# A change to a kernel

A Trainium2 kernel in raw Bass for eight cores. Each change is traced through the code before it is run; then its result is given, and at the end why.

## The inputs

From the reference program:

~~~python
D_MODEL = 1024
BATCH = 1
SEQ = 1024
DEPTH = 1
HEAD_DIM = 64
N_Q_HEADS = 8
N_KV_HEADS = 2
GROUP = N_Q_HEADS // N_KV_HEADS
WINDOW = 128
BLOCK = 128
ATTN_WIDTH = N_Q_HEADS * HEAD_DIM
KV_WIDTH = N_KV_HEADS * HEAD_DIM
CONV_WIDTH_CH = 512
CONV_TAPS = 3
MIX_WIDTH = ATTN_WIDTH + CONV_WIDTH_CH
IN_WIDTH = ATTN_WIDTH + 2 * KV_WIDTH + 3 * CONV_WIDTH_CH
D_FF = 2816
EPS = 1e-6
NEG_INF = -1e30
kernel_name = "hybrid_swa_sink_shortconv_convffn"
_drawn_inputs = setup_inputs
def setup_inputs(seed: int = 0) -> dict:
    key = jax.random.key(seed)
    ks = jax.random.split(key, 16)
    f = jnp.float32
    L = DEPTH
    def gain(k, n):
        return jnp.ones((L, n), f) + 0.05 * jax.random.normal(k, (L, n), f)
    return {
        "x": jax.random.normal(ks[0], (BATCH, SEQ, D_MODEL), f),
        "attn_norm_w": gain(ks[1], D_MODEL),
        "w_in": jax.random.normal(ks[2], (L, D_MODEL, IN_WIDTH), f) * D_MODEL ** -0.5,
        "q_norm_w": gain(ks[3], HEAD_DIM),
        "k_norm_w": gain(ks[4], HEAD_DIM),
        "sinks": 0.5 * jax.random.normal(ks[5], (L, N_Q_HEADS), f),
        "conv_mix_w": jax.random.normal(ks[6], (L, CONV_TAPS, CONV_WIDTH_CH), f) * CONV_TAPS ** -0.5,
        "attn_out_norm_w": gain(ks[7], ATTN_WIDTH),
        "conv_out_norm_w": gain(ks[8], CONV_WIDTH_CH),
        "w_out": jax.random.normal(ks[9], (L, MIX_WIDTH, D_MODEL), f) * MIX_WIDTH ** -0.5,
        "ffn_norm_w": gain(ks[10], D_MODEL),
        "w_up": jax.random.normal(ks[11], (L, D_MODEL, 2 * D_FF), f) * D_MODEL ** -0.5,
        "ffn_conv_w": jax.random.normal(ks[12], (L, CONV_TAPS, 2 * D_FF), f) * CONV_TAPS ** -0.5,
        "w_down": jax.random.normal(ks[13], (L, D_FF, D_MODEL), f) * D_FF ** -0.5,
    }
def setup_inputs(seed=0):
    import zlib
    import numpy as np
    out = dict(_drawn_inputs(seed))
    spreads = {}
    factors = {'sinks': 8.0}
    for name, (base, spread) in spreads.items():
        noise = np.random.default_rng([zlib.crc32(name.encode()), seed]).standard_normal(out[name].shape)
        drawn = base * np.exp(spread * noise) if base else spread * noise
        out[name] = __import__('jax').numpy.asarray(drawn.astype(out[name].dtype))
    for name, factor in factors.items():
        out[name] = (out[name] * factor).astype(out[name].dtype)
    return out
~~~

## The kernel

This version passes the check below. Parts that the changes do not touch are left out, as marked.

~~~python
import numpy as np
import concourse.bass as bass
from concourse import mybir
from contextlib import ExitStack
P = 128
CORES = 8
F32 = mybir.dt.float32
F32R = mybir.dt.float32r
ALU = mybir.AluOpType
ACT = mybir.ActivationFunctionType
D = 1024
SEQ = 1024
OWN = SEQ // CORES
HD = 64
NQ = 8
NKV = 2
GROUP = NQ // NKV
WINDOW = 128
CONV = 512
FF = 2816
TAPS = 3
EPS = 1e-6
NEG = -1e30
KT = D // P
NC = CONV // P
NF = FF // P
LOOK = TAPS - 1
FW = OWN + LOOK
CW = OWN + 2 * LOOK
BACK = LOOK + WINDOW - 1
KW = OWN + BACK
F0 = KW - FW
C0 = KW - CW
G_X = 0
G_F = G_X + KT
G_Q = G_F + KT
G_K = G_Q + 1
G_A = G_K + 1
G_C = G_A + GROUP
T_MIX = G_C + NC
T_FF = T_MIX + NC * TAPS
SINK = T_FF + 2 * NF * TAPS
SINK_H = SINK + NQ
NCOEF = SINK_H + NKV
IDENT = 0
MASK = IDENT + P
MASK_H = MASK + 2 * P
NCONST = MASK_H + BACK
TILE_K, TILE_V, TILE_Q, TILE_C = 0, 1, 2, 2 + GROUP
N_IN = TILE_C + 3 * NC
N_OUT = KT
TILE_OUT = N_IN
TILE_UP = TILE_OUT + N_OUT
CHUNK = 2 * KT * P
SLOTS = 8
OUT_PARTS = [slice(0, 512), slice(512, 768), slice(768, D)]
LAG = 2
RING = LAG + 2
def chunk_order():
    order = [("tiles", t) for t in range(0, TILE_UP, 2)]
    for i in range(NF // 2):
        order += [("tiles", TILE_UP + 4 * i), ("tiles", TILE_UP + 4 * i + 2), ("down", 2 * i)]
    return order
ORDER = chunk_order()
CHUNK_OF = {key: n for n, key in enumerate(ORDER)}
def build(nc):
    x_in_d = nc.dram_tensor("x_cols", (P, KT, KW), F32, kind="ExternalInput").ap()
    coef_d = nc.dram_tensor("coef", (P, NCOEF), F32, kind="ExternalInput").ap()
    const_d = nc.dram_tensor("const", (P, NCONST), F32, kind="ExternalInput").ap()
    w_d = nc.dram_tensor("weights", (len(ORDER), P, CHUNK), F32, kind="ExternalInput").ap()
    out_d = nc.dram_tensor("out_rows", (OWN, D), F32, kind="ExternalOutput").ap()
    with ExitStack() as ctx:
        def sem(name):
            return ctx.enter_context(nc.semaphore(name))
        def sbuf(name, shape, dt=F32):
            return ctx.enter_context(nc.sbuf_tensor(name, shape, dt))
        ring = [sbuf(f"ring{i}", [P, CHUNK]) for i in range(SLOTS)]
        coef = sbuf("coef_sb", [P, NCOEF])
        const = sbuf("const_sb", [P, NCONST])
        ones = sbuf("ones", [P, P])
        head_ones = sbuf("head_ones", [P, P])
        eps = sbuf("eps", [P, 1])
        q_gain = sbuf("q_gain", [P, 1])
        xT = sbuf("xT", [P, KT, KW])
        xg = sbuf("xg", [P, KT, KW])
        xsq = sbuf("xsq", [P, KT, KW])
        x_sum = sbuf("x_sum", [P, KW])
        ln_x = sbuf("ln_x", [P, KW])
        r_x = sbuf("r_x", [P, KW])
        r_xx = sbuf("r_xx", [P, KW])
        k_raw = sbuf("k_raw", [P, KW])
        k_sq = sbuf("k_sq", [P, KW])
        vT = sbuf("vT", [P, KW])
        v_tok = sbuf("v_tok", [P, 3, P])
        q_raw = sbuf("q_raw", [P, GROUP, FW])
        q_sq = sbuf("q_sq", [P, GROUP, FW])
        ln_k = sbuf("ln_k", [P, KW])
        r_k = sbuf("r_k", [P, KW])
        ln_q = sbuf("ln_q", [P, GROUP, FW])
        r_q = sbuf("r_q", [P, GROUP, FW])
        kn = sbuf("kn", [P, KW])
        qn = sbuf("qn", [P, GROUP, FW])
        qn_h = sbuf("qn_h", [P, LOOK * GROUP])
        prob = sbuf("prob", [P, NQ, 2 * P])
        probT = sbuf("probT", [P, 4, GROUP * P])
        mx = sbuf("mx", [P, NQ])
        top = sbuf("top", [P, NQ])
        negm = sbuf("negm", [P, NQ])
# ... lines 109 to 113 left out
        HR = LOOK * GROUP
# ... lines 115 to 138 left out
        x1 = sbuf("x1", [P, KT, FW])
        x1g = sbuf("x1g", [P, KT, FW])
# ... lines 141 to 143 left out
        r_f = sbuf("r_f", [P, FW])
        z = sbuf("z", [P, 2, FW])
        acc_g = sbuf("acc_g", [P, 2, OWN])
        acc_u = sbuf("acc_u", [P, 2, OWN])
        silu_g = sbuf("silu_g", [P, 2, OWN])
        gated = sbuf("gated", [P, 2, OWN])
        act_hi = sbuf("act_hi", [P, RING, OWN], F32R)
        act_lo = sbuf("act_lo", [P, RING, OWN], F32R)
        wd_hi = sbuf("wd_hi", [P, RING, D], F32R)
        wd_lo = sbuf("wd_lo", [P, RING, D], F32R)
        out_sb = prob[:, :, :].rearrange("p h s -> p (h s)")[:, 0:D]
        ident = const[:, IDENT:IDENT + P]
        bank = [ctx.enter_context(nc.psum_tensor(f"bank{i}", [P, 512], F32)) for i in range(8)]
        PROJ = bank[0:3]
        SC = bank[3:7]
        MISC = bank[7]
        PV = [SC[0], SC[2]]
        OUT_BANK = [3, 4, 7, 0, 1, 2, 3, 4]
        UP = bank[0:5]
        SUM_F = bank[5]
        DOWN = bank[6:8]
        TURNED_UP = 4
        TURNED = [UP[(2 * NF - 1 - TURNED_UP) % len(UP)], SUM_F]
        slot_in = [sem(f"slot_in{i}") for i in range(SLOTS)]
        k_tile_in = [sem(f"k_tile_in{i}") for i in range(2)]
        x_in = [sem(f"x_in{i}") for i in range(KT // 2)]
# ... lines 170 to 182 left out
        tile_done = sem("tile_done")
# ... lines 184 to 214 left out
        mix_conv_out = sem("mix_conv_out")
        x1_out = sem("x1_out")
        x1_gained = sem("x1_gained")
        x1_squared = sem("x1_squared")
        x1_added = sem("x1_added")
        x1_summed = sem("x1_summed")
        x1_ln = sem("x1_ln")
        x1_rms = sem("x1_rms")
        z_out = sem("z_out")
        ff_chain = sem("ff_chain")
        silu_out = sem("silu_out")
        gated_out = sem("gated_out")
        act_hi_out = sem("act_hi_out")
        act_lo_out = sem("act_lo_out")
        wd_hi_out = sem("wd_hi_out")
        wd_lo_out = sem("wd_lo_out")
        down_done = sem("down_done")
        out_done = sem("out_done")
        x1_turned = sem("x1_turned")
        residual_out = sem("residual_out")
        out_copied = [sem(f"out_copied{n}") for n in range(len(OUT_PARTS))]
        def col(c):
            return coef[:, c:c + 1]
        def loaded(key):
            n = CHUNK_OF[key]
            return ring[n % SLOTS], slot_in[n % SLOTS], 16 * (n // SLOTS + 1)
        def conv_tile(j, part):
            return TILE_C + 3 * j + part
        block = ctx.enter_context(nc.Block())
        @block.sync
        def _(sp):
            quarter = CHUNK // 4
            for i in range(2):
                sp.dma_start(xT[:, 4 * i:4 * i + 2, :], x_in_d[:, 4 * i:4 * i + 2, :]).then_inc(x_in[2 * i], 16)
                part = slice(i * quarter, (i + 1) * quarter)
                sp.dma_start(ring[0][:, part], w_d[0][:, part]).then_inc(k_tile_in[i], 16)
            sp.dma_start(ring[0][:, 2 * quarter:CHUNK], w_d[0][:, 2 * quarter:CHUNK]).then_inc(slot_in[0], 16)
            sp.dma_start(const[:, :], const_d).then_inc(const_in, 16)
            for n in range(1, len(ORDER)):
                if n >= SLOTS:
                    kind, first = ORDER[n - SLOTS]
                    if kind == "tiles":
                        sp.wait_ge(tile_done, first + 2)
                    else:
                        sp.wait_ge(wd_hi_out, first + 2)
                        sp.wait_ge(wd_lo_out, first + 2)
                sp.dma_start(ring[n % SLOTS][:, :], w_d[n]).then_inc(slot_in[n % SLOTS], 16)
            for n in (1, 2):
                sp.wait_ge(out_copied[n], 1)
                sp.dma_start(out_d[:, OUT_PARTS[n]], out_sb[:, OUT_PARTS[n]]).then_inc(out_stored, 16)
            sp.wait_ge(out_stored, 16 * len(OUT_PARTS))
        @block.gpsimd
        def _(pool):
            pool.memset(eps[:, :], EPS)
            pool.memset(head_ones[:, :], 0.0).then_inc(set_up, 1)
            pool.wait_ge(set_up, 1)
            for h in range(2):
                pool.memset(head_ones[HD * h:HD * (h + 1), HD * h:HD * (h + 1)], 1.0).then_inc(set_up, 1)
            def add_attn_squares(g):
                pool.wait_ge(attn_squared, g + 1)
                pool.tensor_tensor(a_pair[:, g, :], a_sq[:, 2 * g, :], a_sq[:, 2 * g + 1, :], ALU.add).then_inc(attn_added, 1)
            for j in range(1, NC):
                if j == NC - 2:
                    for g in range(2):
                        add_attn_squares(g)
                pool.wait_ge(y_squared, j + 1)
                if j >= 2:
                    pool.wait_ge(y_added, j - 1)
                before = y_sq[:, 0, :] if j == 1 else y_sum[:, :]
                pool.tensor_tensor(y_sum[:, :], before, y_sq[:, j, :], ALU.add).then_inc(y_added, 1)
            for m in range(KT):
                pool.wait_ge(x1_out, m + 1)
                pool.tensor_tensor(x1_sq[:, m, :], x1[:, m, :], x1[:, m, :], ALU.mult).then_inc(x1_squared, 1)
                if m == 0:
                    continue
                pool.wait_ge(x1_squared, m + 1)
                if m >= 2:
                    pool.wait_ge(x1_added, m - 1)
                before = x1_sq[:, 0, :] if m == 1 else x1_sum[:, :]
                pool.tensor_tensor(x1_sum[:, :], before, x1_sq[:, m, :], ALU.add).then_inc(x1_added, 1)
            for f in range(NF):
                src, _, _ = loaded(("down", f - f % 2))
                pool.wait_ge(wd_hi_out, f + 1)
                pool.tensor_tensor(wd_lo[:, f % RING, :], src[:, (f % 2) * D:(f % 2 + 1) * D],
                                  wd_hi[:, f % RING, :].bitcast(F32), ALU.subtract).then_inc(wd_lo_out, 1)
        @block.scalar
        def _(act):
            act.dma_start(coef[:, :], coef_d).then_inc(coef_in, 16)
# ... lines 303 to 305 left out
            def rsqrt_ln(dst, total, width, done):
                act.activation(dst, total, ACT.Ln, bias=eps[:, 0:1], scale=1.0 / width).then_inc(done, 1)
            def rsqrt_exp(dst, ln, done):
                act.activation(dst, ln, ACT.Exp, scale=-0.5).then_inc(done, 1)
# ... lines 310 to 335 left out
            def probT_copy(f):
                act.wait_ge(prob_turned, f + 1)
                act.activation(probT[:, f, :], SC[f][:, :], ACT.Copy).then_inc(probT_out, 1)
# ... lines 339 to 358 left out
            def attn_copy(g):
                act.wait_ge(pv_done[g], 1)
                act.activation(aT[:, 2 * g:2 * g + 2, LOOK:FW], PV[g][:, 0:2 * P].rearrange("p (j t) -> p j t", t=OWN),
                               ACT.Copy).then_inc(attn_out, 1)
            def attn_square(g):
                act.wait_ge(attn_out, g + 2)
                act.activation(a_sq[:, 2 * g:2 * g + 2, :], aT[:, 2 * g:2 * g + 2, :], ACT.Square).then_inc(attn_squared, 1)
# ... lines 366 to 375 left out
            rsqrt_ln(ln_a[:, :], SC[1][:, 0:FW], NQ * HD, attn_ln)
            act.wait_ge(attn_ln, 1)
            rsqrt_exp(r_a[:, :], ln_a[:, :], attn_rms)
            act.wait_ge(conv_chain, 5 * NC)
            act.activation(y_sq[:, NC - 1, :], y[:, NC - 1, :], ACT.Square).then_inc(y_squared, 1)
            act.wait_ge(y_summed, 1)
            rsqrt_ln(ln_c[:, :], SC[3][:, 0:FW], CONV, y_ln)
            act.wait_ge(y_ln, 1)
            rsqrt_exp(r_c[:, :], ln_c[:, :], y_rms)
            for m in range(KT):
                act.wait_ge(x1_out, m + 1)
                act.activation(x1g[:, m, :], x1[:, m, :], ACT.Copy, scale=col(G_F + m)).then_inc(x1_gained, 1)
            act.wait_ge(x1_summed, 1)
            rsqrt_ln(ln_f[:, :], SUM_F[:, 0:FW], D, x1_ln)
            act.wait_ge(x1_ln, 1)
            rsqrt_exp(r_f[:, :], ln_f[:, :], x1_rms)
            def round_down(f):
                src, came, value = loaded(("down", f - f % 2))
                act.wait_ge(came, value)
                if f >= RING:
                    act.wait_ge(down_done, f - RING + 1)
                act.activation(wd_hi[:, f % RING, :], src[:, (f % 2) * D:(f % 2 + 1) * D],
                               ACT.Copy).then_inc(wd_hi_out, 1)
            round_down(0)
            for f in range(NF):
                if f < NF - 1:
                    round_down(f + 1)
                act.wait_ge(ff_chain, 6 * f + 3)
                if f >= 2:
                    act.wait_ge(gated_out, f - 1)
                act.activation(silu_g[:, f % 2, :], acc_g[:, f % 2, :], ACT.Silu).then_inc(silu_out, 1)
                act.wait_ge(gated_out, f + 1)
                act.activation(act_hi[:, f % RING, :], gated[:, f % 2, :], ACT.Copy).then_inc(act_hi_out, 1)
            for n in range(2):
                act.wait_ge(x1_turned, n + 1)
                act.activation(out_sb[:, n * 512:(n + 1) * 512], TURNED[n][:, :], ACT.Copy).then_inc(residual_out, 1)
            act.wait_ge(out_copied[0], 1)
            act.dma_start(out_d[:, OUT_PARTS[0]], out_sb[:, OUT_PARTS[0]]).then_inc(out_stored, 16)
        @block.tensor
        def _(pe):
            def product(out, key, t, rhs, first=0, last=KT, before=None):
                w, came, value = loaded(key)
                in_parts = key == ("tiles", 0) and t == 0
                if not in_parts:
                    pe.wait_ge(came, value)
                for k in range(first, last):
                    if in_parts and k % (KT // 2) == 0:
                        pe.wait_ge(k_tile_in[k // (KT // 2)], 16)
                    if before:
                        before(k)
                    mm = pe.matmul(out, w[:, (t * KT + k) * P:(t * KT + k + 1) * P], rhs(k),
                                   start=k == 0, stop=k == KT - 1)
                return mm
            def project(n, between=None):
                start = F0 if TILE_Q <= n < TILE_C or (n >= TILE_C and (n - TILE_C) % 3 == 2) else \
                    C0 if n >= TILE_C else 0
                if n >= 3:
                    pe.wait_ge(proj_read, n - 2)
                def before(k):
                    if n == 0:
                        pe.wait_ge(x_gained, k + 1)
                    if between:
                        between(k)
                product(PROJ[n % 3][:, 0:KW - start], ("tiles", n - n % 2), n % 2,
                        lambda k: xg[:, k, start:KW], before=before).then_inc(tile_done, 1)
            def turn(g):
                pe.wait_ge(divided, g + 1)
                for s in range(2):
                    for i in range(4):
                        mm = pe.transpose(SC[2 * g + s][:, i * P:(i + 1) * P],
                                          prob[:, 4 * g + i, s * P:(s + 1) * P], ident)
                    mm.then_inc(prob_turned, 1)
            def attend(g):
                pe.wait_ge(probT_out, 2 * g + 2)
                for s in range(2):
                    for kv in range(NKV):
                        rows = slice(HD * kv, HD * (kv + 1))
                        mm = pe.matmul(PV[g][rows, 0:2 * P], v_tok[:, 1 + s, rows],
                                       probT[:, 2 * g + s, 2 * kv * P:2 * (kv + 1) * P], start=s == 0, stop=s == 1)
                mm.then_inc(pv_done[g], 1)
# ... lines 456 to 459 left out
            def sum_squares(k):
                if k == 1:
                    pe.wait_ge(x_added, KT // 2)
                    pe.matmul(MISC[:, 0:KW], ones[:, :], x_sum[:, :], start=True, stop=True).then_inc(x_summed, 1)
# ... lines 464 to 493 left out
            def score_back(kv):
                rows = slice(HD * kv, HD * (kv + 1))
                pe.matmul(MISC[0:HR, kv * BACK:(kv + 1) * BACK], qn_h[rows, :], kn[rows, 0:BACK],
                          start=True, stop=True).then_inc(scores_done, 1)
            def score_other_back(k):
                if k == 2:
                    pe.wait_ge(scores_done, 3)
                    score_back(1)
# ... lines 502 to 532 left out
            def mixer(m, first, last):
                return product(bank[OUT_BANK[m]][:, 0:FW], ("tiles", TILE_OUT + m - m % 2), m % 2,
                               lambda k: mix[:, k, :], first, last)
            AHEAD = 6
# ... lines 537 to 547 left out
            for m in range(AHEAD, KT):
                pe.wait_ge(x1_out, m - AHEAD + 1)
                mixer(m, 0, KT).then_inc(tile_done, 1)
            def up(n):
                if n >= len(UP):
                    pe.wait_ge(z_out, n - len(UP) + 1)
                def gained(k):
                    if n == 0:
                        pe.wait_ge(x1_gained, k + 1 if k < KT - 1 else KT)
                if n == 0:
                    pe.wait_ge(x1_out, AHEAD)
                product(UP[n % len(UP)][:, 0:FW], ("tiles", TILE_UP + n - n % 2), n % 2, lambda k: x1g[:, k, :],
                        before=gained).then_inc(tile_done, 1)
            def down(f, halves=(0, 1)):
                pe.wait_ge(act_lo_out, f + 1)
                pe.wait_ge(wd_lo_out, f + 1)
                r = f % RING
                for n in halves:
                    cols = slice(n * 512, (n + 1) * 512)
                    for i, (a, w) in enumerate(((act_hi, wd_hi), (act_hi, wd_lo), (act_lo, wd_hi))):
                        mm = pe.matmul(DOWN[n][:, :], a[:, r, :], w[:, r, cols], start=f == 0 and i == 0,
                                       stop=f == NF - 1 and i == 2)
                    if f == NF - 1:
                        mm.then_inc(out_done, 1)
                    elif n == 1:
                        mm.then_inc(down_done, 1)
            def turn_mixed():
                for n in range(2):
                    if n == 0:
                        pe.wait_ge(z_out, 2 * NF - TURNED_UP)
                    for i in range(KT // 2):
                        mm = pe.transpose(TURNED[n][:, i * P:(i + 1) * P], x1[:, KT // 2 * n + i, LOOK:FW], ident)
                    mm.then_inc(x1_turned, 1)
            for f in range(NF):
                up(2 * f)
                if f == 0:
                    pe.wait_ge(x1_added, KT - 1)
                    pe.matmul(SUM_F[:, 0:FW], ones[:, :], x1_sum[:, :], start=True, stop=True).then_inc(x1_summed, 1)
                up(2 * f + 1)
                if f >= LAG:
                    down(f - LAG)
            turn_mixed()
            for n in range(2):
                for f in range(NF - LAG, NF):
                    down(f, (n,))
        @block.vector
        def _(dve):
            dve.memset(ones[:, :], 1.0).then_inc(ones_set, 1)
            dve.wait_ge(coef_in, 16)
            def add_x_squares(i):
                dve.wait_ge(x_squared, i + 1)
                if i >= 2:
                    dve.wait_ge(x_added, i - 1)
                dve.tensor_tensor(xsq[:, 0:2, :], xsq[:, 0:2, :], xsq[:, 2 * i:2 * i + 2, :], ALU.add).then_inc(x_added, 1)
# ... lines 602 to 613 left out
            def take(n, dst, factor):
                dve.wait_ge(tile_done, n + 1)
                src = PROJ[n % 3][:, 0:factor.free_size()]
                dve.tensor_tensor(dst, src, factor, ALU.mult).then_inc(proj_read, 1)
            def take_c(j):
                if j == 0:
                    dve.wait_ge(rxx_out, 1)
                take(conv_tile(j, 0), c_sb[:, j % 2, :], r_xx[:, C0:KW])
            def take_u(j):
                dve.wait_ge(proj_read, conv_tile(j, 0) + 1)
                take(conv_tile(j, 1), cu[:, j % 2, :], c_sb[:, j % 2, :])
            def convolve(j):
                taps = [col(T_MIX + TAPS * j + i) for i in range(TAPS)]
                acc, src = cacc[:, j % 2, :], cu[:, j % 2, :]
                dve.wait_ge(proj_read, conv_tile(j, 1) + 1)
                dve.tensor_scalar(acc, src[:, 2:2 + FW], taps[2], None, ALU.mult).then_inc(conv_chain, 1)
                for i in (1, 0):
                    dve.wait_ge(conv_chain, 5 * j + 2 - i)
                    dve.scalar_tensor_tensor(acc, src[:, i:i + FW], taps[i], acc, ALU.mult, ALU.add).then_inc(conv_chain, 1)
                dve.wait_ge(conv_chain, 5 * j + 3)
                dve.tensor_tensor(acc, acc, r_x[:, F0:KW], ALU.mult).then_inc(conv_chain, 1)
            def take_b(j):
                n = conv_tile(j, 2)
                dve.wait_ge(tile_done, n + 1)
                dve.wait_ge(conv_chain, 5 * j + 4)
                dve.tensor_tensor(y[:, j, :], PROJ[n % 3][:, 0:FW], cacc[:, j % 2, :], ALU.mult).then_inc(conv_chain, 1)
                dve.wait_ge(conv_chain, 5 * j + 5)
                dve.sem_inc(proj_read, 1)
            def shifts(n, m_, t_, nm_, s_, sink):
                dve.wait_ge(masked, n + 1)
                dve.tensor_tensor(t_, m_, sink, ALU.max).then_inc(shift, 1)
                dve.wait_ge(shift, 3 * n + 1)
                dve.tensor_scalar(nm_, t_, -1.0, None, ALU.mult).then_inc(shift, 1)
                dve.tensor_tensor(s_, sink, t_, ALU.subtract).then_inc(shift, 1)
            def mask_max(g):
                dve.wait_ge(scores_done, g + 1)
                for h in range(GROUP * g, GROUP * (g + 1)):
                    mm = dve.tensor_tensor_reduce(out=prob[:, h, :], in0=SC[h // 2][:, (h % 2) * 2 * P:(h % 2 + 1) * 2 * P],
                                                  in1=const[:, MASK:MASK + 2 * P], scale=1.0, scalar=-3e38,
                                                  op0=ALU.add, op1=ALU.max, accum_out=mx[:, h:h + 1])
                mm.then_inc(masked, 1)
                cols = slice(GROUP * g, GROUP * (g + 1))
                shifts(g, mx[:, cols], top[:, cols], negm[:, cols], sd[:, cols],
                       coef[:, SINK + GROUP * g:SINK + GROUP * (g + 1)])
            def mask_max_h():
                dve.wait_ge(scores_done, 4)
                for g in range(NKV):
                    mm = dve.tensor_tensor_reduce(out=prob_h[:, g, :], in0=MISC[0:HR, g * BACK:(g + 1) * BACK],
                                                  in1=const[0:HR, MASK_H:MASK_H + BACK], scale=1.0, scalar=-3e38,
                                                  op0=ALU.add, op1=ALU.max, accum_out=mx_h[:, g:g + 1])
                mm.then_inc(masked, 1)
                shifts(2, mx_h[:, :], top_h[:, :], negm_h[:, :], sd_h[:, :], coef[0:HR, SINK_H:SINK_H + NKV])
            def reciprocals(n, d_, e_, s_, r_):
                dve.wait_ge(exps, n + 1)
                dve.tensor_tensor(s_, d_, e_, ALU.add).then_inc(denom, 1)
                dve.wait_ge(denom, 2 * n + 1)
                dve.reciprocal(r_, s_).then_inc(denom, 1)
                dve.wait_ge(denom, 2 * n + 2)
            def divide(g):
                cols = slice(GROUP * g, GROUP * (g + 1))
                reciprocals(g, den[:, cols], es[:, cols], dsum[:, cols], rden[:, cols])
                for h in range(GROUP * g, GROUP * (g + 1)):
                    mm = dve.tensor_scalar(prob[:, h, :], prob[:, h, :], rden[:, h:h + 1], None, ALU.mult)
                mm.then_inc(divided, 1)
            def divide_h():
                reciprocals(2, den_h[:, :], es_h[:, :], dsum_h[:, :], rden_h[:, :])
                for g in range(NKV):
                    mm = dve.tensor_scalar(prob_h[:, g, :], prob_h[:, g, :], rden_h[:, g:g + 1], None, ALU.mult)
                mm.then_inc(divided, 1)
# ... lines 683 to 721 left out
            for i in range(NC):
                dve.scalar_tensor_tensor(mix[:, GROUP + i, :], y[:, i, :], col(G_C + i), r_c[:, :],
                                         ALU.mult, ALU.mult).then_inc(mix_conv_out, 1)
            for m in range(KT):
                dve.wait_ge(tile_done, TILE_OUT + m + 1)
                dve.tensor_tensor(x1[:, m, :], bank[OUT_BANK[m]][:, 0:FW], xT[:, m, F0:KW], ALU.add).then_inc(x1_out, 1)
            def ff_convolve(n):
                f, s = n // 2, n % 2
                zt, acc = z[:, s, :], (acc_g, acc_u)[s][:, f % 2, :]
                taps = [col(T_FF + TAPS * (f + s * NF) + i) for i in range(TAPS)]
                dve.wait_ge(tile_done, TILE_UP + n + 1)
                dve.tensor_tensor(zt, UP[n % len(UP)][:, 0:FW], r_f[:, :], ALU.mult).then_inc(z_out, 1)
                dve.wait_ge(z_out, n + 1)
                dve.tensor_scalar(acc, zt[:, 2:2 + OWN], taps[2], None, ALU.mult).then_inc(ff_chain, 1)
                for i in (1, 0):
                    dve.wait_ge(ff_chain, 3 * n + 2 - i)
                    dve.scalar_tensor_tensor(acc, zt[:, i:i + OWN], taps[i], acc, ALU.mult, ALU.add).then_inc(ff_chain, 1)
            dve.wait_ge(x1_rms, 1)
            for f in range(NF):
                ff_convolve(2 * f)
                ff_convolve(2 * f + 1)
                dve.wait_ge(silu_out, f + 1)
                dve.wait_ge(ff_chain, 6 * f + 6)
                dve.tensor_tensor(gated[:, f % 2, :], silu_g[:, f % 2, :], acc_u[:, f % 2, :], ALU.mult).then_inc(gated_out, 1)
                dve.wait_ge(act_hi_out, f + 1)
                dve.tensor_tensor(act_lo[:, f % RING, :], gated[:, f % 2, :], act_hi[:, f % RING, :].bitcast(F32),
                                  ALU.subtract).then_inc(act_lo_out, 1)
            dve.wait_ge(residual_out, 2)
            for n, part in enumerate(OUT_PARTS):
                half = part.start // 512
                dve.wait_ge(out_done, half + 1)
                dve.tensor_tensor(out_sb[:, part], DOWN[half][:, part.start - 512 * half:part.stop - 512 * half],
                                  out_sb[:, part], ALU.add).then_inc(out_copied[n], 1)
# ... lines 755 to 758 left out
    cols = [list(range(attn, attn + width)), list(range(attn + width, attn + 2 * width))]
# ... lines 760 to 762 left out
        for part in (1, 2, 0):
            first = base + part * CONV + j * P
            cols.append(list(range(first, first + P)))
    tiles = [w_in[:, c] for c in cols]
# ... lines 767 to 772 left out
    for n, (kind, first) in enumerate(ORDER):
        if kind == "tiles":
# ... lines 775 to 792 left out
def coefficients(attn_norm_w, ffn_norm_w, q_norm_w, k_norm_w, attn_out_norm_w, conv_out_norm_w,
# ... lines 794 to 797 left out
    table[:, G_Q] = np.tile(q_norm_w, 2)
    table[:, G_K] = np.tile(k_norm_w, 2)
# ... lines 800 to 803 left out
    order = [GROUP * kv + 2 * g + i for g in range(2) for kv in range(NKV) for i in range(2)]
# ... lines 805 to 820 left out
        cols = np.ascontiguousarray(rows.T.reshape(KT, P, KW).transpose(1, 0, 2))
# ... lines 822 to 827 left out
~~~

## The check

Each version is built for the chip and then run in the instruction-level simulator with its race detector on. The run must end, and the outputs must be finite and agree with the reference within bounds. A version can fail by a data race, a semaphore race, a deadlock, NaN or inf, wrong values, a read of memory that it has not written, or a refusal by the build. The simulator fills memory that was never written with NaN and refuses most reads of bytes that still belong to an earlier tile.

## Change 1, to the kernel above

~~~diff
--- before.py
+++ after.py
@@ -56,13 +56,34 @@
 OUT_PARTS = [slice(0, 512), slice(512, 768), slice(768, D)]
 LAG = 2
 RING = LAG + 2
+RAW_TILES = 6
+PART = KT * P
+PARTS = 7
+SHARED_FROM = 2
 def chunk_order():
     order = [("tiles", t) for t in range(0, TILE_UP, 2)]
-    for i in range(NF // 2):
-        order += [("tiles", TILE_UP + 4 * i), ("tiles", TILE_UP + 4 * i + 2), ("down", 2 * i)]
-    return order
+    order += [("tiles", TILE_UP), ("tiles", TILE_UP + 2)]
+    for i in range(NF // 2 - 1):
+        order += [("tiles", TILE_UP + 4 * i + 4), ("down", 2 * i), ("tiles", TILE_UP + 4 * i + 6)]
+    return order + [("down", NF - 2)]
 ORDER = chunk_order()
 CHUNK_OF = {key: n for n, key in enumerate(ORDER)}
+def split_blocks():
+    blocks = []
+    for f in range(NF):
+        blocks += [("up", 2 * f), ("up", 2 * f + 1)]
+        if f >= LAG:
+            blocks.append(("down", f - LAG))
+    return blocks + [("down", f) for f in range(NF - LAG, NF)]
+BLOCKS = split_blocks()
+BLOCK_OF = {key: b for b, key in enumerate(BLOCKS)}
+def rest_engine(b):
+    kind, i = BLOCKS[b]
+    if b < 7:
+        return "pool" if b in (0, 2) else "dve"
+    return "dve" if kind == "down" or i % 8 == 7 else "pool"
+def rests_by(engine, b):
+    return sum(rest_engine(c) == engine for c in range(b + 1))
 def build(nc):
     x_in_d = nc.dram_tensor("x_cols", (P, KT, KW), F32, kind="ExternalInput").ap()
     coef_d = nc.dram_tensor("coef", (P, NCOEF), F32, kind="ExternalInput").ap()
@@ -75,6 +96,8 @@
         def sbuf(name, shape, dt=F32):
             return ctx.enter_context(nc.sbuf_tensor(name, shape, dt))
         ring = [sbuf(f"ring{i}", [P, CHUNK]) for i in range(SLOTS)]
+        part_hi = [sbuf(f"part_hi{i}", [P, PART], F32R) for i in range(SHARED_FROM)]
+        part_lo = [sbuf(f"part_lo{i}", [P, PART], F32R) for i in range(SHARED_FROM)]
         coef = sbuf("coef_sb", [P, NCOEF])
         const = sbuf("const_sb", [P, NCONST])
         ones = sbuf("ones", [P, P])
@@ -82,27 +105,12 @@
         eps = sbuf("eps", [P, 1])
         q_gain = sbuf("q_gain", [P, 1])
         xT = sbuf("xT", [P, KT, KW])
-        xg = sbuf("xg", [P, KT, KW])
-        xsq = sbuf("xsq", [P, KT, KW])
         x_sum = sbuf("x_sum", [P, KW])
         ln_x = sbuf("ln_x", [P, KW])
         r_x = sbuf("r_x", [P, KW])
         r_xx = sbuf("r_xx", [P, KW])
-        k_raw = sbuf("k_raw", [P, KW])
-        k_sq = sbuf("k_sq", [P, KW])
-        vT = sbuf("vT", [P, KW])
-        v_tok = sbuf("v_tok", [P, 3, P])
-        q_raw = sbuf("q_raw", [P, GROUP, FW])
-        q_sq = sbuf("q_sq", [P, GROUP, FW])
-        ln_k = sbuf("ln_k", [P, KW])
-        r_k = sbuf("r_k", [P, KW])
-        ln_q = sbuf("ln_q", [P, GROUP, FW])
-        r_q = sbuf("r_q", [P, GROUP, FW])
-        kn = sbuf("kn", [P, KW])
-        qn = sbuf("qn", [P, GROUP, FW])
         qn_h = sbuf("qn_h", [P, LOOK * GROUP])
         prob = sbuf("prob", [P, NQ, 2 * P])
-        probT = sbuf("probT", [P, 4, GROUP * P])
         mx = sbuf("mx", [P, NQ])
         top = sbuf("top", [P, NQ])
         negm = sbuf("negm", [P, NQ])
@@ -149,8 +157,31 @@
         gated = sbuf("gated", [P, 2, OWN])
         act_hi = sbuf("act_hi", [P, RING, OWN], F32R)
         act_lo = sbuf("act_lo", [P, RING, OWN], F32R)
-        wd_hi = sbuf("wd_hi", [P, RING, D], F32R)
-        wd_lo = sbuf("wd_lo", [P, RING, D], F32R)
+        xg_hi = sbuf("xg_hi", [P, KT, FW], F32R)
+        xg_lo = sbuf("xg_lo", [P, KT, FW], F32R)
+        h_hi = sbuf("h_hi", [P, KT, FW], F32R)
+        h_lo = sbuf("h_lo", [P, KT, FW], F32R)
+        with ExitStack() as early:
+            def early_sbuf(name, shape):
+                return early.enter_context(nc.sbuf_tensor(name, shape, F32))
+            xg = early_sbuf("xg", [P, KT, KW])
+            xsq = early_sbuf("xsq", [P, KT, KW])
+            k_raw = early_sbuf("k_raw", [P, KW])
+            k_sq = early_sbuf("k_sq", [P, KW])
+            vT = early_sbuf("vT", [P, KW])
+            v_tok = early_sbuf("v_tok", [P, 3, P])
+            q_raw = early_sbuf("q_raw", [P, GROUP, FW])
+            q_sq = early_sbuf("q_sq", [P, GROUP, FW])
+            ln_k = early_sbuf("ln_k", [P, KW])
+            r_k = early_sbuf("r_k", [P, KW])
+            ln_q = early_sbuf("ln_q", [P, GROUP, FW])
+            r_q = early_sbuf("r_q", [P, GROUP, FW])
+            kn = early_sbuf("kn", [P, KW])
+            qn = early_sbuf("qn", [P, GROUP, FW])
+            probT = early_sbuf("probT", [P, 4, GROUP * P])
+        for i in range(SHARED_FROM, PARTS):
+            part_hi.append(sbuf(f"part_hi{i}", [P, PART], F32R))
+            part_lo.append(sbuf(f"part_lo{i}", [P, PART], F32R))
         out_sb = prob[:, :, :].rearrange("p h s -> p (h s)")[:, 0:D]
         ident = const[:, IDENT:IDENT + P]
         bank = [ctx.enter_context(nc.psum_tensor(f"bank{i}", [P, 512], F32)) for i in range(8)]
@@ -162,8 +193,8 @@
         UP = bank[0:5]
         SUM_F = bank[5]
         DOWN = bank[6:8]
-        TURNED_UP = 4
-        TURNED = [UP[(2 * NF - 1 - TURNED_UP) % len(UP)], SUM_F]
+        TURNED = SUM_F
+        TURN_AT = (4, 8)
         slot_in = [sem(f"slot_in{i}") for i in range(SLOTS)]
         k_tile_in = [sem(f"k_tile_in{i}") for i in range(2)]
         x_in = [sem(f"x_in{i}") for i in range(KT // 2)]
@@ -215,6 +246,15 @@
         mix_conv_out = sem("mix_conv_out")
         x1_out = sem("x1_out")
         x1_gained = sem("x1_gained")
+        xg_hi_out = sem("xg_hi_out")
+        xg_lo_out = sem("xg_lo_out")
+        h_out = sem("h_out")
+        h_hi_out = sem("h_hi_out")
+        h_lo_out = sem("h_lo_out")
+        tap_out = sem("tap_out")
+        part_hi_out = sem("part_hi_out")
+        rest_by_pool = sem("rest_by_pool")
+        rest_by_dve = sem("rest_by_dve")
         x1_squared = sem("x1_squared")
         x1_added = sem("x1_added")
         x1_summed = sem("x1_summed")
@@ -226,8 +266,6 @@
         gated_out = sem("gated_out")
         act_hi_out = sem("act_hi_out")
         act_lo_out = sem("act_lo_out")
-        wd_hi_out = sem("wd_hi_out")
-        wd_lo_out = sem("wd_lo_out")
         down_done = sem("down_done")
         out_done = sem("out_done")
         x1_turned = sem("x1_turned")
@@ -240,6 +278,26 @@
             return ring[n % SLOTS], slot_in[n % SLOTS], 16 * (n // SLOTS + 1)
         def conv_tile(j, part):
             return TILE_C + 3 * j + part
+        def raw_block(b):
+            kind, i = BLOCKS[b]
+            key = ("tiles", TILE_UP + i - i % 2) if kind == "up" else ("down", i - i % 2)
+            src, came, value = loaded(key)
+            return src[:, (i % 2) * PART:(i % 2 + 1) * PART], came, value
+        def rest_done(b):
+            engine = rest_engine(b)
+            return (rest_by_pool if engine == "pool" else rest_by_dve), rests_by(engine, b)
+        def block_used(b):
+            kind, i = BLOCKS[b]
+            return (tile_done, TILE_UP + i + 1) if kind == "up" else (down_done, i + 1)
+        def chain_count(n):
+            return 5 * ((n + 1) // 2) + 2 * ((n + 1) % 2)
+        def bank_read(n):
+            return (z_out, n + 1) if n < RAW_TILES else (ff_chain, chain_count(n))
+        def subtract_rest(engine, b, done):
+            src, _, _ = raw_block(b)
+            engine.wait_ge(part_hi_out, b + 1)
+            engine.tensor_tensor(part_lo[b % PARTS][:, :], src, part_hi[b % PARTS][:, :].bitcast(F32),
+                                 ALU.subtract).then_inc(done, 1)
         block = ctx.enter_context(nc.Block())
         @block.sync
         def _(sp):
@@ -253,11 +311,12 @@
             for n in range(1, len(ORDER)):
                 if n >= SLOTS:
                     kind, first = ORDER[n - SLOTS]
-                    if kind == "tiles":
+                    if kind == "tiles" and first < TILE_UP:
                         sp.wait_ge(tile_done, first + 2)
                     else:
-                        sp.wait_ge(wd_hi_out, first + 2)
-                        sp.wait_ge(wd_lo_out, first + 2)
+                        for i in range(2):
+                            b = BLOCK_OF[("up", first - TILE_UP + i) if kind == "tiles" else ("down", first + i)]
+                            sp.wait_ge(*rest_done(b))
                 sp.dma_start(ring[n % SLOTS][:, :], w_d[n]).then_inc(slot_in[n % SLOTS], 16)
             for n in (1, 2):
                 sp.wait_ge(out_copied[n], 1)
@@ -277,6 +336,8 @@
                 if j == NC - 2:
                     for g in range(2):
                         add_attn_squares(g)
+                if j == NC - 1:
+                    subtract_rest(pool, 0, rest_by_pool)
                 pool.wait_ge(y_squared, j + 1)
                 if j >= 2:
                     pool.wait_ge(y_added, j - 1)
@@ -292,11 +353,16 @@
                     pool.wait_ge(x1_added, m - 1)
                 before = x1_sq[:, 0, :] if m == 1 else x1_sum[:, :]
                 pool.tensor_tensor(x1_sum[:, :], before, x1_sq[:, m, :], ALU.add).then_inc(x1_added, 1)
-            for f in range(NF):
-                src, _, _ = loaded(("down", f - f % 2))
-                pool.wait_ge(wd_hi_out, f + 1)
-                pool.tensor_tensor(wd_lo[:, f % RING, :], src[:, (f % 2) * D:(f % 2 + 1) * D],
-                                  wd_hi[:, f % RING, :].bitcast(F32), ALU.subtract).then_inc(wd_lo_out, 1)
+            subtract_rest(pool, 2, rest_by_pool)
+            pool.wait_ge(xg_lo_out, KT)
+            pool.wait_ge(x1_rms, 1)
+            for i in range(2):
+                half = slice(i * KT // 2, (i + 1) * KT // 2)
+                pool.tensor_tensor(x1g[:, half, :], x1g[:, half, :],
+                                   r_f[:, :].unsqueeze(1).broadcast_to((P, KT // 2, FW)), ALU.mult).then_inc(h_out, 1)
+            for b in range(7, len(BLOCKS)):
+                if rest_engine(b) == "pool":
+                    subtract_rest(pool, b, rest_by_pool)
         @block.scalar
         def _(act):
             act.dma_start(coef[:, :], coef_d).then_inc(coef_in, 16)
@@ -376,39 +442,79 @@
             rsqrt_ln(ln_a[:, :], SC[1][:, 0:FW], NQ * HD, attn_ln)
             act.wait_ge(attn_ln, 1)
             rsqrt_exp(r_a[:, :], ln_a[:, :], attn_rms)
+            def round_block(b):
+                src, came, value = raw_block(b)
+                act.wait_ge(came, value)
+                if b == SHARED_FROM:
+                    act.wait_ge(tile_done, N_IN)
+                if b >= PARTS:
+                    act.wait_ge(*block_used(b - PARTS))
+                act.activation(part_hi[b % PARTS][:, :], src, ACT.Copy).then_inc(part_hi_out, 1)
+            round_block(0)
             act.wait_ge(conv_chain, 5 * NC)
             act.activation(y_sq[:, NC - 1, :], y[:, NC - 1, :], ACT.Square).then_inc(y_squared, 1)
             act.wait_ge(y_summed, 1)
             rsqrt_ln(ln_c[:, :], SC[3][:, 0:FW], CONV, y_ln)
             act.wait_ge(y_ln, 1)
             rsqrt_exp(r_c[:, :], ln_c[:, :], y_rms)
+            round_block(1)
+            round_block(2)
+            def round_gained(m):
+                act.wait_ge(x1_gained, m + 1)
+                act.activation(xg_hi[:, m, :], x1g[:, m, :], ACT.Copy).then_inc(xg_hi_out, 1)
             for m in range(KT):
                 act.wait_ge(x1_out, m + 1)
                 act.activation(x1g[:, m, :], x1[:, m, :], ACT.Copy, scale=col(G_F + m)).then_inc(x1_gained, 1)
+                if m >= 1:
+                    round_gained(m - 1)
+                if m == 4:
+                    round_block(3)
+            round_gained(KT - 1)
             act.wait_ge(x1_summed, 1)
             rsqrt_ln(ln_f[:, :], SUM_F[:, 0:FW], D, x1_ln)
             act.wait_ge(x1_ln, 1)
             rsqrt_exp(r_f[:, :], ln_f[:, :], x1_rms)
-            def round_down(f):
-                src, came, value = loaded(("down", f - f % 2))
-                act.wait_ge(came, value)
+            def first_tap(f):
+                n = 2 * f
+                tap = col(T_FF + TAPS * f + LOOK)
+                if n < RAW_TILES:
+                    act.wait_ge(z_out, n + 1)
+                    src = z[:, n % 2, LOOK:FW]
+                else:
+                    act.wait_ge(tile_done, TILE_UP + n + 1)
+                    src = UP[n % len(UP)][:, LOOK:FW]
+                act.activation(acc_g[:, f % 2, :], src, ACT.Copy, scale=tap).then_inc(tap_out, 1)
+            def round_gated(f):
+                act.wait_ge(gated_out, f + 1)
                 if f >= RING:
                     act.wait_ge(down_done, f - RING + 1)
-                act.activation(wd_hi[:, f % RING, :], src[:, (f % 2) * D:(f % 2 + 1) * D],
-                               ACT.Copy).then_inc(wd_hi_out, 1)
-            round_down(0)
+                act.activation(act_hi[:, f % RING, :], gated[:, f % 2, :], ACT.Copy).then_inc(act_hi_out, 1)
+            round_block(4)
             for f in range(NF):
-                if f < NF - 1:
-                    round_down(f + 1)
-                act.wait_ge(ff_chain, 6 * f + 3)
+                if f == 0:
+                    for i in range(2):
+                        half = slice(i * KT // 2, (i + 1) * KT // 2)
+                        act.wait_ge(h_out, i + 1)
+                        act.activation(h_hi[:, half, :], x1g[:, half, :], ACT.Copy).then_inc(h_hi_out, 1)
+                ahead = [BLOCK_OF[("up", 2 * f + 4 + i)] for i in range(2) if f + 2 < NF]
+                ahead += [BLOCK_OF[("down", f)]]
+                first_tap(f)
+                if f >= 1:
+                    round_gated(f - 1)
+                if len(ahead) == 3:
+                    for b in ahead[:2]:
+                        if b > 4:
+                            round_block(b)
+                act.wait_ge(ff_chain, chain_count(2 * f))
                 if f >= 2:
                     act.wait_ge(gated_out, f - 1)
                 act.activation(silu_g[:, f % 2, :], acc_g[:, f % 2, :], ACT.Silu).then_inc(silu_out, 1)
-                act.wait_ge(gated_out, f + 1)
-                act.activation(act_hi[:, f % RING, :], gated[:, f % 2, :], ACT.Copy).then_inc(act_hi_out, 1)
-            for n in range(2):
-                act.wait_ge(x1_turned, n + 1)
-                act.activation(out_sb[:, n * 512:(n + 1) * 512], TURNED[n][:, :], ACT.Copy).then_inc(residual_out, 1)
+                round_block(ahead[-1])
+                if f in TURN_AT:
+                    n = TURN_AT.index(f)
+                    act.wait_ge(x1_turned, n + 1)
+                    act.activation(out_sb[:, n * 512:(n + 1) * 512], TURNED[:, :], ACT.Copy).then_inc(residual_out, 1)
+            round_gated(NF - 1)
             act.wait_ge(out_copied[0], 1)
             act.dma_start(out_d[:, OUT_PARTS[0]], out_sb[:, OUT_PARTS[0]]).then_inc(out_stored, 16)
         @block.tensor
@@ -549,44 +655,60 @@
                 pe.wait_ge(x1_out, m - AHEAD + 1)
                 mixer(m, 0, KT).then_inc(tile_done, 1)
             def up(n):
+                b = BLOCK_OF[("up", n)]
+                hi, lo = part_hi[b % PARTS], part_lo[b % PARTS]
+                a_hi, a_lo = (xg_hi, xg_lo) if n < RAW_TILES else (h_hi, h_lo)
+                out = UP[n % len(UP)][:, 0:FW]
                 if n >= len(UP):
-                    pe.wait_ge(z_out, n - len(UP) + 1)
-                def gained(k):
-                    if n == 0:
-                        pe.wait_ge(x1_gained, k + 1 if k < KT - 1 else KT)
+                    pe.wait_ge(*bank_read(n - len(UP)))
                 if n == 0:
                     pe.wait_ge(x1_out, AHEAD)
-                product(UP[n % len(UP)][:, 0:FW], ("tiles", TILE_UP + n - n % 2), n % 2, lambda k: x1g[:, k, :],
-                        before=gained).then_inc(tile_done, 1)
+                if n == RAW_TILES:
+                    pe.wait_ge(h_lo_out, 2)
+                pe.wait_ge(part_hi_out, b + 1)
+                for k in range(KT):
+                    if n == 0:
+                        pe.wait_ge(xg_lo_out, k + 1)
+                    w = hi[:, k * P:(k + 1) * P]
+                    pe.matmul(out, w, a_hi[:, k, :], start=k == 0, stop=False)
+                    pe.matmul(out, w, a_lo[:, k, :], start=False, stop=False)
+                pe.wait_ge(*rest_done(b))
+                for k in range(KT):
+                    mm = pe.matmul(out, lo[:, k * P:(k + 1) * P], a_hi[:, k, :], start=False, stop=k == KT - 1)
+                mm.then_inc(tile_done, 1)
             def down(f, halves=(0, 1)):
+                b = BLOCK_OF[("down", f)]
+                w_hi, w_lo = part_hi[b % PARTS], part_lo[b % PARTS]
                 pe.wait_ge(act_lo_out, f + 1)
-                pe.wait_ge(wd_lo_out, f + 1)
+                pe.wait_ge(*rest_done(b))
                 r = f % RING
                 for n in halves:
                     cols = slice(n * 512, (n + 1) * 512)
-                    for i, (a, w) in enumerate(((act_hi, wd_hi), (act_hi, wd_lo), (act_lo, wd_hi))):
-                        mm = pe.matmul(DOWN[n][:, :], a[:, r, :], w[:, r, cols], start=f == 0 and i == 0,
+                    for i, (a, w) in enumerate(((act_hi, w_hi), (act_hi, w_lo), (act_lo, w_hi))):
+                        mm = pe.matmul(DOWN[n][:, :], a[:, r, :], w[:, cols], start=f == 0 and i == 0,
                                        stop=f == NF - 1 and i == 2)
                     if f == NF - 1:
                         mm.then_inc(out_done, 1)
                     elif n == 1:
                         mm.then_inc(down_done, 1)
-            def turn_mixed():
-                for n in range(2):
-                    if n == 0:
-                        pe.wait_ge(z_out, 2 * NF - TURNED_UP)
-                    for i in range(KT // 2):
-                        mm = pe.transpose(TURNED[n][:, i * P:(i + 1) * P], x1[:, KT // 2 * n + i, LOOK:FW], ident)
-                    mm.then_inc(x1_turned, 1)
+            def turn_mixed(n):
+                if n == 0:
+                    pe.wait_ge(x1_ln, 1)
+                else:
+                    pe.wait_ge(residual_out, n)
+                for i in range(KT // 2):
+                    mm = pe.transpose(TURNED[:, i * P:(i + 1) * P], x1[:, KT // 2 * n + i, LOOK:FW], ident)
+                mm.then_inc(x1_turned, 1)
             for f in range(NF):
                 up(2 * f)
                 if f == 0:
                     pe.wait_ge(x1_added, KT - 1)
                     pe.matmul(SUM_F[:, 0:FW], ones[:, :], x1_sum[:, :], start=True, stop=True).then_inc(x1_summed, 1)
                 up(2 * f + 1)
+                if f in TURN_AT:
+                    turn_mixed(TURN_AT.index(f))
                 if f >= LAG:
                     down(f - LAG)
-            turn_mixed()
             for n in range(2):
                 for f in range(NF - LAG, NF):
                     down(f, (n,))
@@ -722,30 +844,65 @@
             for i in range(NC):
                 dve.scalar_tensor_tensor(mix[:, GROUP + i, :], y[:, i, :], col(G_C + i), r_c[:, :],
                                          ALU.mult, ALU.mult).then_inc(mix_conv_out, 1)
+            subtract_rest(dve, 1, rest_by_dve)
+            def gained_rest(m):
+                dve.wait_ge(xg_hi_out, m + 1)
+                dve.tensor_tensor(xg_lo[:, m, :], x1g[:, m, :], xg_hi[:, m, :].bitcast(F32), ALU.subtract).then_inc(xg_lo_out, 1)
             for m in range(KT):
                 dve.wait_ge(tile_done, TILE_OUT + m + 1)
                 dve.tensor_tensor(x1[:, m, :], bank[OUT_BANK[m]][:, 0:FW], xT[:, m, F0:KW], ALU.add).then_inc(x1_out, 1)
+                if m >= 2:
+                    gained_rest(m - 2)
+            for m in (KT - 2, KT - 1):
+                gained_rest(m)
+            subtract_rest(dve, 3, rest_by_dve)
             def ff_convolve(n):
-                f, s = n // 2, n % 2
-                zt, acc = z[:, s, :], (acc_g, acc_u)[s][:, f % 2, :]
-                taps = [col(T_FF + TAPS * (f + s * NF) + i) for i in range(TAPS)]
+                f, part = n // 2, n % 2
+                acc = (acc_g, acc_u)[part][:, f % 2, :]
+                taps = [col(T_FF + TAPS * (f + part * NF) + i) for i in range(TAPS)]
+                src = UP[n % len(UP)]
                 dve.wait_ge(tile_done, TILE_UP + n + 1)
-                dve.tensor_tensor(zt, UP[n % len(UP)][:, 0:FW], r_f[:, :], ALU.mult).then_inc(z_out, 1)
-                dve.wait_ge(z_out, n + 1)
-                dve.tensor_scalar(acc, zt[:, 2:2 + OWN], taps[2], None, ALU.mult).then_inc(ff_chain, 1)
-                for i in (1, 0):
-                    dve.wait_ge(ff_chain, 3 * n + 2 - i)
-                    dve.scalar_tensor_tensor(acc, zt[:, i:i + OWN], taps[i], acc, ALU.mult, ALU.add).then_inc(ff_chain, 1)
+                if n < RAW_TILES:
+                    src = z[:, n % 2, :]
+                    if n >= 2:
+                        dve.wait_ge(ff_chain, chain_count(n - 2))
+                    dve.tensor_tensor(src, UP[n % len(UP)][:, 0:FW], r_f[:, :], ALU.mult).then_inc(z_out, 1)
+                    dve.wait_ge(z_out, n + 1)
+                done = chain_count(n - 1) if n else 0
+                if part == 0:
+                    dve.wait_ge(tap_out, f + 1)
+                else:
+                    dve.tensor_scalar(acc, src[:, LOOK:FW], taps[2], None, ALU.mult).then_inc(ff_chain, 1)
+                    done += 1
+                    dve.wait_ge(ff_chain, done)
+                dve.scalar_tensor_tensor(acc, src[:, 1:1 + OWN], taps[1], acc, ALU.mult, ALU.add).then_inc(ff_chain, 1)
+                dve.wait_ge(ff_chain, done + 1)
+                last = dve.scalar_tensor_tensor(acc, src[:, 0:OWN], taps[0], acc, ALU.mult, ALU.add)
+                last.then_inc(ff_chain, 1)
+            def gated_rest(f):
+                dve.wait_ge(act_hi_out, f + 1)
+                dve.tensor_tensor(act_lo[:, f % RING, :], gated[:, f % 2, :], act_hi[:, f % RING, :].bitcast(F32),
+                                  ALU.subtract).then_inc(act_lo_out, 1)
             dve.wait_ge(x1_rms, 1)
             for f in range(NF):
                 ff_convolve(2 * f)
+                if f == 0:
+                    for i in range(2):
+                        half = slice(i * KT // 2, (i + 1) * KT // 2)
+                        dve.wait_ge(h_hi_out, i + 1)
+                        dve.tensor_tensor(h_lo[:, half, :], x1g[:, half, :], h_hi[:, half, :].bitcast(F32),
+                                          ALU.subtract).then_inc(h_lo_out, 1)
+                if f >= 1:
+                    gated_rest(f - 1)
+                ahead = [BLOCK_OF[("up", 2 * f + 4 + i)] for i in range(2) if f + 2 < NF] + [BLOCK_OF[("down", f)]]
+                for b in ahead:
+                    if b > 3 and rest_engine(b) == "dve":
+                        subtract_rest(dve, b, rest_by_dve)
                 ff_convolve(2 * f + 1)
                 dve.wait_ge(silu_out, f + 1)
-                dve.wait_ge(ff_chain, 6 * f + 6)
+                dve.wait_ge(ff_chain, chain_count(2 * f + 1))
                 dve.tensor_tensor(gated[:, f % 2, :], silu_g[:, f % 2, :], acc_u[:, f % 2, :], ALU.mult).then_inc(gated_out, 1)
-                dve.wait_ge(act_hi_out, f + 1)
-                dve.tensor_tensor(act_lo[:, f % RING, :], gated[:, f % 2, :], act_hi[:, f % RING, :].bitcast(F32),
-                                  ALU.subtract).then_inc(act_lo_out, 1)
+            gated_rest(NF - 1)
             dve.wait_ge(residual_out, 2)
             for n, part in enumerate(OUT_PARTS):
                 half = part.start // 512
~~~

### Trace

**Step 1, the diff in order.**
- Constants and ORDER: up chunks now run ahead of down chunks. BLOCKS, `rest_engine` and `rests_by` are new.
- SBUF: `wd_hi`/`wd_lo` go; `part_hi`/`part_lo` (7 each) come, with `xg_hi`, `xg_lo`, `h_hi`, `h_lo`. Fifteen tensors move into an inner ExitStack whose space parts 2 to 6 reuse.
- PSUM: `TURNED` is now only SUM_F (bank 5), used twice.
- Semaphores: nine added, two removed. Helpers are added.
- sync: ring release by `rest_done`. gpsimd: rests of blocks, scaling of `x1g`. scalar: rounding, first tap, turned copies.
- tensor: `up` in three products, `down` from parts, `turn_mixed(n)`. vector: rests and a new convolution.

**Step 2, space.** Removed: 2·4·4096 = 32768 B. Added permanently: 4·4096 + 4·4160 = 33024 B. The early set is 42744 B (two of 8224, six of 1028, `k_raw`, `k_sq`, `vT`, `ln_k`, `r_k`, `kn`, with 1536, five of 2080 for `q_raw`, `q_sq`, `ln_q`, `r_q`, `qn`, and 8192). Added up: 16448 + 6168 + 1536 + 10400 + 8192 = 42744. The ten reused parts take 40960 and fit inside. Growth is 256 B. The declarations at 109-138 are left out, so the total cannot be formed; growth is small.

**Step 3, block numbers.** BLOCKS = up0, up1, up2, up3, up4, up5, down0 (b=6), up6 (7), up7 (8), down1 (9), and so on: down(f) is 6+3f up to f=19 (63), then down20=64, down21=65. ACT rounds 0, 1, 2, 3, 4; at f=0 it skips 4, then does 5 and 6; f=1: 7, 8, 9; f=19: 61, 62, 63; f=20: 64; f=21: 65. That is ascending, so `part_hi_out >= b+1` means block b. DVE does 1, 3, 4, 5, 6, 8, 9; Pool does 0, 2, 7, 10, 11; both ascend, matching `rests_by`.

**Step 4, does the reused SBUF collide with early tensors?** hi2/lo2 cover bytes 0-8192, inside `xg`. ACT has `if b == SHARED_FROM: act.wait_ge(tile_done, N_IN)`, N_IN=18, the last reader of `xg`. Pool writes lo2 after `part_hi_out >= 3`. hi3/lo3 cover the tail of `xg` and `xsq`; the `xsq` adds precede `x_summed`, hence the projections' consumers, and x1. hi4 to lo6 cover k, v, q and `probT`; block 4 is rounded after `x1_summed`, behind every PE attention product. No overlap in time remains on the printed lines.

**Step 5, ring.** Chunk 13 (up0/1) sits in slot 5 after `tile_done >= 12`; chunk 14 after 14; chunk 15 (up4/5) after 16; chunk 16 (down0/1) after 18. Chunk 21 replaces 13 and waits for the rests of blocks 0 and 1, Pool's first and DVE's first. A rest follows its `part_hi_out`, so both readers have finished. Chunk 24 waits for blocks 6 and 9, done by DVE at f=0 and f=1, while ACT needs it at f=6 (block 22). Closed both ways.

**Step 6, part reuse.** `act.wait_ge(*block_used(b - PARTS))`: b=7 waits tile_done 27; b=13 (ACT f=3) waits down_done 1. `up` increments after its lo products, `down` after its n=1 products, so Pool's and DVE's lo writes are covered too. b=65 waits on block 58, up40.

**Step 7, can ACT, PE and DVE wait in a ring?** At trip f, up(2f+4) needs block 3f-3 = down(f-3), run by PE in trip f-1; that needs `act_lo_out >= f-2`, DVE trip f-2. down(f)'s rounding needs up(2f+1), whose bank wait is DVE trip f-2. DVE's rest of down(f) needs ACT past Silu(f), which needs only `chain_count(2f)`, already made by `ff_convolve(2f)`. At f=0, ACT waits `h_out`: Pool needs `xg_lo_out` 8 and `x1_rms`, neither behind ACT's wait. DVE waits `tap_out` 1 and gets it afterwards. At f=20, block 64 needs down(17), PE trip 19. No cycle.

**Step 8, counts.** `chain_count`: 2, 5, 7, 10. Even tiles give two increments, odd ones three. For n=0 DVE waits 1 before its last tap; for n=1, `done` goes 2, 3, then waits 4. These agree.

**Step 9, PSUM banks.** up(5) waits z_out 1, up(10) z_out 6, up(11) ff_chain chain_count(6)=17. For n>=6 both ACT and DVE read the bank; DVE first waits `tap_out >= f+1`, so the two never overlap, which matters because the Trainium skill's PSUM page makes even two engines' reads of one bank a collision. ACT's tap at f+1 reads bank n+2, a different one. Banks 3 and 4 last held mixers 6 and 7; up(0) waits all eight `xg_lo_out`, each after its x1. SUM_F: turn 0 waits `x1_ln`, turn 1 waits `residual_out` 1 from ACT f=4. PE reaches the f=4 turn with blocks 10 and 11 rounded at ACT f=2, so ACT's wait there is met.

**Step 10, small buffers.** `acc_g[f%2]` is overwritten by ACT's tap; Silu(f-2) finished, since `round_gated(f-2)` waited for gated. `gated[f%2]`: DVE saw act_hi_out f-1, and its own read is earlier than the `ff_chain` increments of trip f that it waits for before the write. `act_hi[f%4]` waits down_done f-3. z is rewritten after chain_count(n-2), which includes ACT's tap through `tap_out`. `x1g` is scaled in place only after `xg_lo_out >= KT`, its last old reader.

**Step 11, values.** Tiles 0 to 5 use gained x and multiply by `r_f`; from 6 on, h already holds `r_f`, and the convolution reads the bank unscaled. up(6) waits `h_lo_out` 2. Three products hi·hi, hi·lo and lo·hi mirror `down`; the first has start, the others accumulate alone in their bank. The weight slice k·P inside a 1024-wide half equals (t·KT+k)·P.

**Step 12, legality.** Pool touches SBUF only. Each DVE instruction has at most one PSUM tensor input. F32R operands are written as F32R; widths 130 and 512 are even.

**Step 13, weighing.** No printed line fails. The riskiest access is ACT's write of hi2 over `xg`, closed by `act.wait_ge(tile_done, N_IN)`. What remains open is the unseen SBUF total, 256 B larger, and the builder's treatment of the broadcast operand. The forecast is a pass.

Verdict before the run: it passes the check (chance of passing: 83 in 100).

### Result

The version passed the check. It also gave the right result on a Trainium2 chip.

## Why change 1 passed

A near version deadlocked:

~~~text
DeadlockException: Deadlock detected!
simulate(): machine quiescent with 21 timeline(s) still parked — deadlock:
  core 0 I-110: parked on SemWait { wait: SyncWait { sync_type: semaphore, id: 173, ant_name: Some("rest_by_dve"), wait_mode: sem_ge_imm, wait_value: Some(8), wait_reg: None }, receive_overhead_ns: 0 }
  core 0 I-1303: parked on SemWait { wait: SyncWait { sync_type: semaphore, id: 170, ant_name: Some("up_read"), wait_mode: sem_ge_imm, wait_value: Some(1), wait_reg: None }, receive_overhead_ns: 12 }
[cut]
~~~

From that version to this one:

~~~diff
--- before.py
+++ after.py
@@ -253,5 +253,4 @@
         h_lo_out = sem("h_lo_out")
         tap_out = sem("tap_out")
-        up_read = sem("up_read")
         part_hi_out = sem("part_hi_out")
         rest_by_pool = sem("rest_by_pool")
@@ -293,4 +292,6 @@
         def chain_count(n):
             return 5 * ((n + 1) // 2) + 2 * ((n + 1) % 2)
+        def bank_read(n):
+            return (z_out, n + 1) if n < RAW_TILES else (ff_chain, chain_count(n))
         def subtract_rest(engine, b, done):
             src, _, _ = raw_block(b)
@@ -660,5 +661,5 @@
                 out = UP[n % len(UP)][:, 0:FW]
                 if n >= len(UP):
-                    pe.wait_ge(up_read, n - len(UP) + 1)
+                    pe.wait_ge(*bank_read(n - len(UP)))
                 if n == 0:
                     pe.wait_ge(x1_out, AHEAD)
@@ -879,7 +880,4 @@
                 last = dve.scalar_tensor_tensor(acc, src[:, 0:OWN], taps[0], acc, ALU.mult, ALU.add)
                 last.then_inc(ff_chain, 1)
-            def free_bank(n):
-                dve.wait_ge(ff_chain, chain_count(n))
-                dve.sem_inc(up_read, 1)
             def gated_rest(f):
                 dve.wait_ge(act_hi_out, f + 1)
~~~

The easiest break is the bank handshake: the tensor engine may not restart an `UP` bank until its readers are done, and that wait needs an increment some engine really makes. The rule comes from the code: a `wait_ge` ends only if its increments are issued.

In the passing version `pe.wait_ge(*bank_read(n - len(UP)))` uses counts DVE makes anyway. `up(5)` waits `z_out` 1, and `up(11)` waits `ff_chain` 17. `tap_out` puts ACT's read before DVE's last increment on the even tiles.

The near version waited on `up_read`. Its only increment shown is inside `free_bank`. The diff removes that definition and no call, and a call left in the passing version would name an undefined function, so nothing called it. `up(5)` then asks for `up_read` 1, which matches I-1303.

The other line follows. Without `up(5)`, block 5 is not released, so ACT cannot round block 12 (`down` 2). DVE has done blocks 1, 3, 4, 5, 6, 8 and 9, seven rests, and 8 would be block 12. I-110 is likely the sync queue, wanting to refill the slot of the chunk `("down", 2)`. The message names no engine, and the other parked timelines are cut.

The trace in hindsight. The forecast was right. Step 9 decided it with "up(5) waits z_out 1", backed by steps 7 and 8.

Step 9, "For n>=6 both ACT and DVE read the bank": only even n. `first_tap` takes `n = 2 * f`, so odd tiles are read by DVE alone.
Step 7, "down(f)'s rounding needs up(2f+1)": not at f=1, where block 9 needs block 2, `up(2)`; at f=0 block 6 needs none. It also fails at f=20 and f=21, where the blocks needed are `down(17)` and `up(40)`, as steps 7 and 6 themselves say.
Step 7, "up(2f+4) needs block 3f-3 = down(f-3)": only from f=3; block 7 needs block 0, `up(0)`, and block 10 needs block 3, `up(3)`.
Step 7, Silu(f) "needs only `chain_count(2f)`": from f=2 it also waits `gated_out` f-1, which DVE made in trip f-2, so no ring closes.
Step 4, "hi4 to lo6 cover k, v, q and probT" leaves out the last 64 bytes of `xsq`, if tensors are packed in order. That placement is a guess, and some early readers are left out.

The result settles step 2's unseen SBUF total and step 13's broadcast operand.

To carry over. When a change moves a PSUM bank's release to another semaphore, find the call that issues each increment, not just the helper defining it, and count the first wait, here `up(5)`.
